# A change to a kernel

A Trainium2 kernel in Tile. Each change is traced through the code before it is run; then its result is given, and at the end why.

## The inputs

From the reference program:

~~~python
D_MODEL = 1024
BATCH = 1
SEQ = 512
DEPTH = 1
GRID_W = 64
CTX_LEN = 256
N_MOD = 6
EPS = 1e-6
NEG_INF = -1e30
D_MIX = D_MODEL
NA_HEAD_DIM = 64
D_NA = D_MIX // 2
NA_HEADS = D_NA // NA_HEAD_DIM
NA_WIN_H = 8
NA_WIN_W = 16
RPB_H = 2 * NA_WIN_H - 1
RPB_W = 2 * NA_WIN_W - 1
D_HY = D_MIX // 4
HY_ORDER = 2
HY_SHORT = 3
HY_EMB = 33
HY_FILT = 64
HY_FAST_DECAY = 0.3
HY_SLOW_DECAY = 1.5
HY_TARGET = 1e-2
D_CF = D_MIX - D_NA - D_HY
CF_KERNEL = 31
D_IN = 3 * D_NA + (HY_ORDER + 1) * D_HY + 2 * D_CF
N_EXPERTS = 16
EC_CAPACITY = 2
EXPERT_FF = 2 * D_MODEL
kernel_name = 'hybrid_na_hyena_conformer_ecmoe_dit'
~~~

The reference program's inputs, by name, type and shape:

~~~text
x: float32 [1, 512, 1024]
c: float32 [1, 1024]
ctx: float32 [1, 256, 1024]
c_ctx: float32 [1024]
w_mod: float32 [1, 1024, 6144]
b_mod: float32 [1, 6144]
norm1_g: float32 [1, 1024]
norm2_g: float32 [1, 1024]
w_in: float32 [1, 1024, 2816]
na_rpb: float32 [1, 8, 15, 31]
hy_short_w: float32 [1, 3, 768]
hy_short_b: float32 [1, 768]
hy_filt_w1: float32 [1, 33, 64]
hy_filt_b1: float32 [1, 64]
hy_filt_freq: float32 [1, 64]
hy_filt_w2: float32 [1, 64, 64]
hy_filt_b2: float32 [1, 64]
hy_filt_w3: float32 [1, 64, 1024]
hy_bias_d: float32 [1, 2, 256]
cf_dw_w: float32 [1, 31, 256]
cf_dw_b: float32 [1, 256]
cf_ln_g: float32 [1, 256]
cf_ln_b: float32 [1, 256]
w_out: float32 [1, 1024, 1024]
router_w: float32 [1, 1024, 16]
expert_w1: float32 [1, 16, 1024, 2048]
expert_w3: float32 [1, 16, 1024, 2048]
expert_w2: float32 [1, 16, 2048, 1024]
final_norm_g: float32 [1024]
~~~

## The kernel

This version passes the check below. Parts that the changes do not touch are left out, as marked.

~~~python
import math
from collections import deque
from contextlib import ExitStack
import concourse.bass as bass
import concourse.tile as tile
from concourse import mybir
from concourse._compat import with_exitstack
FT = mybir.dt.float32
FR = mybir.dt.float32r
I32 = mybir.dt.int32
U32 = mybir.dt.uint32
AF = mybir.ActivationFunctionType
OP = mybir.AluOpType
AX = mybir.AxisListType
PSUM = bass.MemoryType.PSUM
D = 1024
S = 512
NCTX = 256
E = 16
CAP = 64
FF = 2048
EPS = 1e-6
NU = 21
RPBW = 63
# ... lines 25 to 33 left out
for _name, _w in (("id", 128), ("mask", 96)):
    C1[_name] = slice(_n, _n + _w)
    _n += _w
C1N = _n
KB = [0, 8, 24, 32]
TYPE = [0, 1, 1, 2]
OFF = [15, 7, -1]
@with_exitstack
def hybrid_kernel(ctx: ExitStack, tc: tile.TileContext, a, out: bass.AP):
    nc = tc.nc
    small = ctx.enter_context(tc.tile_pool(name="small", bufs=1))
    big = ctx.enter_context(tc.tile_pool(name="big", bufs=NU))
    work = ctx.enter_context(tc.tile_pool(name="work", bufs=9))
    psum = ctx.enter_context(tc.tile_pool(name="psum", bufs=2, space=PSUM))
# ... lines 48 to 50 left out
    def U(name, dt=FT):
        used[0] += 1
        assert used[0] <= NU, name
        return big.tile([128, 2048], dt, name=name, tag="U")
    loads = deque()
    def pump(keep=0):
        while loads and loads[0] is not None and used[0] < NU - keep and len(ready) < limit[0]:
            loads.popleft()()
    def free(k=1, keep=0):
        used[0] -= k
        pump(keep)
    def free_only(k=1):
        used[0] -= k
    def psA(name="psA"):
        return psum.tile([128, 512], FT, name=name, tag="A", bufs=4)
    def psT(name="psT"):
        return psum.tile([128, 512], FT, name=name, tag="T", bufs=2)
    def psY(name="psY"):
        return psum.tile([128, 512], FT, name=name, tag="Y", bufs=2)
    def W(name="w", dt=FT):
        return work.tile([128, 514], dt, name=name, tag="w")[:, 0:512]
    mm = nc.tensor.matmul
    alt = [0]
    def copy(out_, in_):
        alt[0] ^= 1
        if alt[0]:
            nc.scalar.activation(out_, in_, AF.Copy)
        else:
            nc.vector.tensor_copy(out_, in_)
    p1 = small.tile([128, P1N], FT, name="p1")
    nc.scalar.dma_start(p1, a["p1"])
    c1 = small.tile([128, C1N], FT, name="c1")
    nc.scalar.dma_start(c1, a["c1"])
    ident = c1[:, C1["id"]]
    bmod = small.tile([32, 512], FT, name="bmod", tag="s2")
    nc.scalar.dma_start(bmod, a["bmod"])
    eps = small.tile([128, 1], FT, name="eps")
    nc.vector.memset(eps, EPS)
    ones = small.tile([128, 128], FT, name="ones")
    nc.vector.memset(ones, 1.0 / 256.0)
    g1bc = small.tile([128, D], FT, name="g1bc")
    A1 = small.tile([128, 2, 8], FT, name="A1")
    B1 = small.tile([128, 2, 8], FT, name="B1")
    A2 = small.tile([128, 8], FT, name="A2")
    B2 = small.tile([128, 8], FT, name="B2")
    rwA = small.tile([128, 8, 32], FT, name="rwA")
    nc.vector.memset(rwA, 0.0)
    rsum = small.tile([128, 16], FT, name="rsum")
# ... lines 99 to 102 left out
    rwB = small.tile([128, 16], FT, name="rwB")
    def small_t(name, n, dt=FT, bufs=4):
        return work.tile([128, n], dt, name=name, tag=name, bufs=bufs)
    def rsqrt_mean(dst, ss, n):
        v = small_t("rv", n)
        t = small_t("rt", n)
        y = small_t("ry", n, I32)
        nc.vector.tensor_scalar(v, ss, 1.0 / D, EPS, op0=OP.mult, op1=OP.add)
# ... lines 111 to 121 left out
    def load(key, src, view=lambda t: t):
        def go():
            t = U("ld")
            nc.sync.dma_start(view(t), src)
            ready[key] = t
        loads.append(go)
    def take(key):
        while key not in ready:
            assert loads and used[0] < NU, key
            go = loads.popleft()
            if go is not None:
                go()
        return ready.pop(key)
    def load_x(tag, i):
        def go():
            t = U("ld")
            nc.sync.dma_start(t.rearrange("p (b d) -> p b d", b=2), x[:, 2 * i:2 * i + 2])
            ready[tag, i] = t
        loads.append(go)
    v512 = lambda t: t.rearrange("p (k n) -> p k n", n=512)
    def load_dz():
        t = U("ld")
        nc.sync.dma_start(t[0:33, 1024:1536], a["zt"])
        nc.sync.dma_start(t[0:1, 1536:2048], a["drow"])
        nc.sync.dma_start(t[:, :1024].rearrange("p (j n) -> p j n", n=256),
                          a["decay"].rearrange("(j p) n -> p j n", p=128))
        ready["dz"] = t
    loads.append(load_dz)
    load_x("x", 0)
    def load_w3():
        t = U("ld")
        nc.sync.dma_start(t[0:64, :1024], a["fw3"])
        nc.sync.dma_start(t[64:128, :1024], a["fw3"])
        ready["fw3"] = t
    loads.append(load_w3)
    load_x("x", 1)
    def load_wm(g, k):
        c0 = 512 * ADA_C0[g]
        if g < 2:
            load(("wm", g, k), a["w_mod"][k * 128:(k + 1) * 128, c0:c0 + 2048])
        else:
            load(("wm", g, k), a["w_mod"][k * 256:(k + 1) * 256, c0:c0 + 1024].rearrange("(k p) n -> p k n", p=128),
                 lambda t: t.rearrange("p (k n) -> p k n", n=1024))
    ADA_C0 = [0, 4, 8, 10]
    def load_win(c, u):
        n, c0 = CH[c]
        w_in = a["w_in"][:, c0:c0 + n]
        kk = 2048 // n
        load(("win", c, u), w_in[u * kk * 128:(u + 1) * kk * 128].rearrange("(k p) n -> p k n", p=128),
             lambda t: t.rearrange("p (k n) -> p k n", n=n))
    CH = {"cf": (512, 2304), "hy0": (512, 1536), "hy1": (256, 2048), "q": (512, 0), "k": (512, 512), "v": (512, 1024)}
    for k in range(8):
        load_wm(0, k)
        if k == 3:
            load("dft", a["dft"].rearrange("(j p) f -> p j f", p=128), v512)
    load_win("cf", 0)
    load_win("cf", 1)
    load_wm(1, 0)
    load_win("hy1", 0)
    for k in range(1, 8):
        load_wm(1, k)
        if k == 3:
            load_win("hy0", 0)
        if k == 5:
            load("wf", a["wf"].rearrange("(j p) m f -> p j (m f)", p=128), lambda t: t.rearrange("p (j n) -> p j n", n=1024))
    load_win("hy0", 1)
    load("wi", a["wi"].rearrange("(j p) m t -> p j (m t)", p=128), v512)
    for k in range(4):
        load_wm(2, k)
    load("ctx", a["ctx"].rearrange("(j p) d -> p j d", p=128), lambda t: t.rearrange("p (k n) -> p k n", n=1024))
    for c in "qvk":
        if c != "q":
            loads.append(None)
        load_win(c, 0)
        load_win(c, 1)
    loads.append(None)
    for n in range(2):
        for u in range(2):
            load(("wo", n, u), a["w_out"][u * 512:(u + 1) * 512, n * 512:(n + 1) * 512].rearrange("(k p) n -> p k n", p=128),
                 v512)
    load_x("xr", 0)
    load_x("xr", 1)
    for e in range(E):
        for k in range(8):
            load(("w1", e, k), a["w1"][e, k * 128:(k + 1) * 128, :])
            load(("w3", e, k), a["w3"][e, k * 128:(k + 1) * 128, :])
        if e == 0:
            for k in range(4):
                load_wm(3, k)
        for j in range(8):
            load(("w2", e, j), a["w2"][e, j * 256:(j + 1) * 256].rearrange("(k p) n -> p k n", p=128),
                 lambda t: t.rearrange("p (k n) -> p k n", n=1024))
    def norm_rows(src, n, dst, ss, name):
        for i in range(n):
            nc.scalar.activation(dst[i], src[i], AF.Square, accum_out=ss[:, i:i + 1])
        rs = small.tile([128, n], FT, name=name)
        rsqrt_mean(rs, ss[:, :n], n)
        for i in range(n):
            nc.vector.tensor_scalar(dst[i], src[i], rs[:, i:i + 1], None, op0=OP.mult)
    xa = [take(("x", 0)), take(("x", 1))]
    ss = small.tile([128, 4], FT, name="ssx")
    xn = [U("xn0"), U("xn1")]
    pump(8)
    half = lambda t, i: t[:, i * D:(i + 1) * D]
    norm_rows([half(xa[b // 2], b % 2) for b in range(4)], 4, [half(xn[b // 2], b % 2) for b in range(4)], ss, "rsx")
    free_only(2)
    hr = [U("hr0"), U("hr1")]
    def transpose_rows(src, n, dst, ncol):
        for i in range(n):
            for k4 in range(2):
                p = psT("pT")
                for k in range(4):
                    nc.tensor.transpose(p[:, k * 128:(k + 1) * 128],
                                        src[i][:, (4 * k4 + k) * 128:(4 * k4 + k + 1) * 128], ident)
                copy(dst(k4, i), p.rearrange("p (k n) -> p k n", n=128) if n == 2 else
                     p.rearrange("p (k r c) -> p k r c", r=2, c=64))
    transpose_rows([half(xn[b // 2], b % 2) for b in range(4)], 4,
                   lambda k4, b: v512(hr[k4]).rearrange("p k (c r) -> p k r c", r=8)[:, :, 2 * b:2 * b + 2], 512)
    free_only(2)
    sc2 = small.tile([128, 2, 8], FT, name="sc2")
    nc.scalar.activation(sc2.rearrange("p v k -> p (v k)"), p1[:, 0:16], AF.Silu)
    SC = small.tile([128, 8, 32], FT, name="SC")
    nc.vector.tensor_copy(SC.rearrange("p k (v n) -> p v k n", v=2),
                          sc2[:, :, :, None].to_broadcast([128, 2, 8, 16]))
    dz = take("dz")
    fw3 = take("fw3")
    decay = dz[:, :1024].rearrange("p (j n) -> p j n", n=256)
    fb1, ffr, fb2 = (p1[:, P1["fb"].start + i:P1["fb"].start + i + 1] for i in range(3))
    TWO_PI = 2 * math.pi
    C_HI = 6.28125
    C_MID = float(int((TWO_PI - C_HI) * 2 ** 21)) / 2 ** 21
    C_LO = TWO_PI - C_HI - C_MID
    MAGIC = 12582912.0
    def filt_layer(dst, w, rhs, b):
        m = dst.shape[0]
        ps = psA("pF")
        mm(ps[0:m], w, rhs, start=True, stop=True)
        arg = W("arg")[0:m]
# ... lines 260 to 276 left out
    nc.scalar.activation(fw3s[:, 0:1024], fw3[:, 0:1024], AF.Copy)
    nc.gpsimd.tensor_sub(fw3s[:, 1024:2048], fw3[:, 0:1024], fw3s[:, 0:1024].bitcast(FT))
    free_only(1)
    hf = [U("hf0"), U("hf1")]
    hfv = [half(hf[j // 2], j % 2) for j in range(4)]
    def filt_out():
        for j in range(4):
            for n in range(2):
                ps = psA("pF")
                for q in range(2):
                    mm(ps, h2s[:, j * 128:(j + 1) * 128], fw3s[:, q * 1024 + n * 512:q * 1024 + (n + 1) * 512],
# ... lines 288 to 292 left out
        nc.vector.tensor_add(hfv[0][0:1, 0:512], hfv[0][0:1, 0:512], dz[0:1, 1536:2048])
        free_only(3)
        sm = U("sm")
        df = U("df")
        for j in range(4):
            nc.vector.tensor_add(v512(sm)[:, j], hfv[j][:, 0:512], hfv[j][:, 512:1024])
            nc.vector.tensor_sub(v512(df)[:, j], hfv[j][:, 512:1024], hfv[j][:, 0:512])
        free_only(2)
        return sm, df
    K = []
    def spectrum(sm, df):
        dft = v512(take("dft"))
        K.extend([U("K0"), U("K1")])
        for f in range(2):
            for ri, rhs in enumerate((sm, df)):
                pe, po = psA("pK"), psA("pK")
                for j in range(4):
                    c = ri * 256 + f * 128
                    mm(pe if j < 2 else po, dft[:, j, c:c + 128], v512(rhs)[:, j], start=(j % 2 == 0), stop=(j % 2 == 1))
                od = W("od")
                nc.scalar.activation(od, po, AF.Copy)
                nc.vector.tensor_add(v512(K[0])[:, 2 * f + ri], pe, od)
                nc.vector.tensor_sub(v512(K[1])[:, 2 * f + ri], pe, od)
        free_only(3)
    def adaln(g):
        ncol, c0 = ADA[g]
        ps = psY("pM")
        j0 = 2 if g == 3 else 0
        per = 2048 // (512 * ncol)
        for k in range(8):
            if k % per == 0:
                w = take(("wm", g, k // per)).rearrange("p (k j n) -> p k j n", k=per, n=512)
            for j in range(ncol):
                q = 32 * (j0 + j)
                mm(ps[q:q + 32], SC[:, k, :], w[:, k % per, j], start=(k == 0), stop=False)
            if k % per == per - 1:
                free_only(1)
                pump(ADA_KEEP[g])
                yield
        for j in range(ncol):
            q = 32 * (j0 + j)
            mm(ps[q:q + 32], ident[0:32, c0 + j:c0 + j + 1].to_broadcast([32, 32]), bmod, start=False, stop=True)
        row = W("mrow")
        pr = slice(32 * j0, 32 * (j0 + ncol))
        nc.scalar.activation(row[pr], ps[pr], AF.Copy)
        yield
        def bcast(dst, i, m):
            q = psY("pB")
            for j, r in enumerate(i):
                mm(q[m * j:m * j + m], ident[pr, r:r + 1].to_broadcast([32 * ncol, m]), row[pr], start=True, stop=True)
            copy(dst, q)
# ... lines 344 to 350 left out
        mT = work.tile([128, 4, 8], FT, name="mT", tag="mT", bufs=2)
# ... lines 352 to 354 left out
        def ab(dst, j, v, gain):
            d = dst.rearrange("p (j b) -> p j b", j=2)
            if gain is None:
                nc.vector.tensor_copy(d, m4[:, j:j + 2, v])
            else:
                nc.vector.scalar_tensor_tensor(d, m4[:, j:j + 2, v], 1.0, gain.rearrange("p (j b) -> p j b", j=2),
                                               op0=OP.add, op1=OP.mult)
# ... lines 362 to 378 left out
    ADA_KEEP = [6, 5, 5, 3]
    ADA = [(4, 0), (4, 4), (2, 8), (2, 10)]
    sm, df = filt_out()
    for _ in adaln(0):
        pass
    def modulate_split(src, n, v, name):
        nu = (8 * n) // 2048
        hi = [U(name + "h", FR) for _ in range(nu)]
        lo = [U(name + "l", FR) for _ in range(nu)]
        per = 2048 // n
        at = lambda t, k: t[k // per].rearrange("p (k n) -> p k n", n=n)[:, k % per]
        for k in range(8):
            nc.vector.tensor_scalar(src(k), src(k), A1[:, v, k:k + 1], B1[:, v, k:k + 1], op0=OP.mult, op1=OP.add)
            nc.scalar.activation(at(hi, k), src(k), AF.Copy)
            nc.vector.tensor_sub(at(lo, k), src(k), at(hi, k).bitcast(FT))
        return (lambda k: at(hi, k)), (lambda k: at(lo, k))
    hh, hl = modulate_split(lambda k: v512(hr[k // 4])[:, k % 4], 512, 0, "h")
    free_only(2)
    spectrum(sm, df)
    pump(6)
    def split(raw, keep):
        hi = U("wh", FR)
        lo = U("wl", FR)
        for i in range(4):
            s = slice(i * 512, (i + 1) * 512)
            nc.scalar.activation(hi[:, s], raw[:, s], AF.Copy)
            nc.gpsimd.tensor_sub(lo[:, s], raw[:, s], hi[:, s].bitcast(FT))
        free(1, keep)
        return hi, lo
    def mm3(ps, l, r, start, stop):
        mm(ps, l[0], r[0], start=start, stop=False)
        mm(ps, l[0], r[1], start=False, stop=False)
        mm(ps, l[1], r[0], start=False, stop=stop)
    mixh, mixl = {}, {}
    def mix_alloc(i):
        mixh[i] = U(f"mixh{i}", FR)
        mixl[i] = U(f"mixl{i}", FR)
    def mix_store(i, k, src):
        h = v512(mixh[i])[:, k]
        nc.scalar.activation(h, src, AF.Copy)
        nc.vector.tensor_sub(v512(mixl[i])[:, k], src, h.bitcast(FT))
    glu = U("glu")
    ycv = U("ycv")
    glt = [glu[:, i * 1024:i * 1024 + 542] for i in range(2)]
    yc = [v512(ycv)[:, i] for i in range(2)]
    tr = lambda t: t.rearrange("p (r c) -> p c r", r=8)
    cr = lambda t: t.rearrange("p (c r) -> p c r", r=8)
# ... lines 426 to 430 left out
    def evac_cf(m, ps):
        if m >= 2:
            sig[m - 2] = W("sig")
            nc.scalar.activation(sig[m - 2], ps, AF.Sigmoid)
        else:
            nc.vector.tensor_mul(tr(glt[m][:, 15:527]), cr(ps), cr(sig[m]))
    def conv_cf():
        for i in range(2):
            nc.vector.tensor_scalar(yc[i], glt[i][:, 0:512], cw[:, i, 0:1],
                                    p1[:, P1["cb"].start + i:P1["cb"].start + i + 1], op0=OP.mult, op1=OP.add)
            for j in range(1, 31):
                nc.vector.scalar_tensor_tensor(yc[i], glt[i][:, j:j + 512], cw[:, i, j:j + 1], yc[i],
                                               op0=OP.mult, op1=OP.add)
                if j % 2 == 0:
                    yield
    def ln_cf():
        ps = psY("pL")
# ... lines 448 to 450 left out
        for i in range(2):
            nc.vector.tensor_sub(yc[i], yc[i], ps)
            sq.append(W("sq"))
            nc.scalar.activation(sq[i], yc[i], AF.Square)
        yield
        ps = psY("pL")
        for i in range(2):
# ... lines 458 to 460 left out
        nc.scalar.activation(sd, ps, AF.Sqrt, bias=eps)
        nc.vector.reciprocal(rs, sd)
        for i in range(2):
# ... lines 464 to 467 left out
            mix_store(1, 2 + i, yc[i])
        free_only(2)
        yield
    sw = p1[:, P1["sw"]].rearrange("p (i k) -> p i k", i=6)
    hx = [None, None, None]
    def evac_hy(i, ps):
# ... lines 474 to 477 left out
        u = work.tile([128, 514], FT, name="u", tag="w")
        nc.vector.memset(u[:, 0:1], 0.0)
        nc.vector.memset(u[:, 513:514], 0.0)
        nc.scalar.activation(tr(u[:, 1:513]), cr(ps), AF.Copy)
        d = v512(hx[0])[:, i] if i < 4 else v512(hx[1])[:, i - 4]
        nc.vector.tensor_scalar(d, u[:, 1:513], sw[:, i, 1:2], p1[:, P1["sb"].start + i:P1["sb"].start + i + 1],
                                op0=OP.mult, op1=OP.add)
        nc.vector.scalar_tensor_tensor(d, u[:, 0:512], sw[:, i, 0:1], d, op0=OP.mult, op1=OP.add)
        nc.vector.scalar_tensor_tensor(d, u[:, 2:514], sw[:, i, 2:3], d, op0=OP.mult, op1=OP.add)
    def hyena():
        wf = take("wf").rearrange("p (j m f) -> p j m f", j=2, m=2)
        wi = take("wi").rearrange("p (j m t) -> p j m t", j=4, m=2)
        hz = v512(hx[1])
        zT = hx[1][:, 1024:2048].rearrange("p (m j c) -> p m j c", m=2, j=2)
        for o in range(2):
# ... lines 493 to 495 left out
            for i in range(2):
# ... lines 497 to 500 left out
                fold.append(f)
            yield
            for m in range(2):
                p = psT("pT")
# ... lines 505 to 508 left out
                copy(zT[:, m], p.rearrange("p (j c) -> p j c", j=2))
            yield
            Y = U("Y")
            Yv = Y.rearrange("p (f m c) -> p f m c", f=4, m=2)
            Kv = [k_.rearrange("p (f r o c) -> p f r o c", f=2, r=2, o=2)[:, :, :, o] for k_ in K]
            for f in range(4):
# ... lines 515 to 521 left out
                nc.vector.tensor_mul(tb, ps, Kv[f // 2][:, f % 2, 1:2].to_broadcast([128, 2, 256]))
                nc.gpsimd.tensor_sub(Yv[:, f, 0], ta[:, 0], tb[:, 1])
                nc.gpsimd.tensor_add(Yv[:, f, 1], ta[:, 1], tb[:, 0])
                yield
            yield
            for i in range(2):
                ps = psY("pH").rearrange("p (m t) -> p m t", m=2)
# ... lines 529 to 535 left out
                nc.vector.tensor_sub(cv[:, 511:255:-1], ps[:, 0], ym[:, 0:256])
                gate = v512(hx[0])[:, 2 * o + i]
                if o == 0:
                    nc.vector.tensor_mul(hz[:, i], cv, gate)
                else:
                    nc.vector.tensor_mul(cv, cv, gate)
                    mix_store(1, i, cv)
                yield
            free_only(1)
        free_only(6)
        pump(PKEEP[0])
    Q, KK, kv = [], [], {}
    HALF = [slice(0, 64), slice(64, 128)]
    def evac_q(m, ps):
        if m % 2 == 0:
            Q.append(U("Q", FR))
        for s in range(2):
            r, o = HALF[s], HALF[1 - s]
            c = slice((2 * (m % 2) + s) * 512, (2 * (m % 2) + s + 1) * 512)
            nc.scalar.activation(Q[-1][r, c], ps[r], AF.Copy, scale=-0.125)
            nc.vector.scalar_tensor_tensor(Q[-1][o, c], ps[r], -0.125, Q[-1][r, c].bitcast(FT), op0=OP.mult, op1=OP.subtract)
    def dup_k(hi, lo, ps):
        for s in range(2):
            r, o = HALF[s], HALF[1 - s]
            nc.scalar.activation(hi[s][r], ps[r], AF.Copy)
            nc.scalar.activation(hi[s][o], ps[r], AF.Copy)
            nc.vector.tensor_sub(lo[r], ps[r], hi[s][r].bitcast(FT))
    def evac_k(m, ps):
        t = KK[m]
        dup_k([t[:, 0:512], t[:, 512:1024]], t[:, 1024:1536], ps)
    def evac_v(b, ps):
        if b == 0:
            kv["v"] = U("v")
        copy(v512(kv["v"])[:, b], ps)
    PKEEP = [11]
    def project(c, ntile, evac, order=None, ctx_part=None, keep=0):
        n, _ = CH[c]
        pss = {}
        nu = 2 if n == 512 else 1
        kk = 8 // nu
        parts = []
        for u in range(nu):
            raw = take(("win", c, u))
            hi, lo = split(raw, keep)
            vw = lambda t: t.rearrange("p (k n) -> p k n", n=n)
            hi, lo = vw(hi), vw(lo)
            parts.append((hi, lo))
            for m in (order or range(ntile)):
                if u == 0:
                    pss[m] = psA("pP")
                for k in range(kk):
                    kg = u * kk + k
                    s = slice(m * 128, (m + 1) * 128)
                    st, sp = kg == 0, kg == 7
                    if c == "v":
                        mm3(pss[m], (hh(kg)[:, s], hl(kg)[:, s]), (hi[:, k], lo[:, k]), st, sp)
                    else:
                        mm3(pss[m], (hi[:, k, s], lo[:, k, s]), (hh(kg), hl(kg)), st, sp)
                if u == nu - 1:
                    evac(m, pss.pop(m))
                yield
            if ctx_part is None:
                free(2, keep)
        if ctx_part is not None:
            yield from ctx_part(parts)
            free(2 * nu, keep)
    def drive(main, *bg):
        bg = [b for b in bg if b is not None]
        for _ in main:
            for b in list(bg):
                if next(b, "end") == "end":
                    bg.remove(b)
        return bg
    def finish(*gens):
        for g in gens:
            for _ in g:
                pass
    ada1 = adaln(1)
    rest = drive(project("cf", 4, evac_cf, order=[2, 3, 0, 1], keep=5), ada1)
    conv = conv_cf()
    finish(ada1)
    ada2 = adaln(2)
    drive(project("hy1", 2, lambda m, ps: evac_hy(m + 4, ps), keep=5), ada2)
    hyg = hyena()
    drive(project("hy0", 4, evac_hy, keep=5), ada2, hyg)
    finish(ada2)
    def ctx_prep():
        cx = take("ctx")
        rows = [half(cx, i) for i in range(2)]
        cn = U("cn")
        cnr = [half(cn, i) for i in range(2)]
        ssc = small.tile([128, 2], FT, name="ssc")
        norm_rows(rows, 2, cnr, ssc, "rsc")
        free_only(1)
        yield
        hcr = U("hcr")
        v256 = hcr.rearrange("p (k n) -> p k n", n=256)
        transpose_rows(cnr, 2, lambda k4, i: v256[:, 4 * k4:4 * k4 + 4, 128 * i:128 * i + 128], 256)
        free_only(1)
        yield
        kv["hc"] = modulate_split(lambda k: v256[:, k], 256, 1, "hc")
        free_only(1)
        yield
    ctxp = ctx_prep()
    drive(project("q", 4, evac_q, keep=6), ctxp, hyg, hyg)
    finish(ctxp, hyg)
    def ctx_k(parts):
        ch, cl = kv["hc"]
        KK.extend([U("KK", FR) for _ in range(4)])
        kv["kcl"] = U("kcl", FR)[:, 0:1024].rearrange("p (m n) -> p m n", n=256)
        for m2 in range(2):
            ps = psA("pC").rearrange("p (m n) -> p m n", n=256)
            for mi in range(2):
                m = 2 * m2 + mi
                s = slice(m * 128, (m + 1) * 128)
                for kg in range(8):
                    hi, lo = parts[kg // 4]
                    mm3(ps[:, mi], (hi[:, kg % 4, s], lo[:, kg % 4, s]), (ch(kg), cl(kg)), kg == 0, kg == 7)
                t = KK[m]
                dup_k([t[:, 1536:1792], t[:, 1792:2048]], kv["kcl"][:, m], ps[:, mi])
    def ctx_v(parts):
        ch, cl = kv["hc"]
        for j in range(2):
            ps = psA("pC")
            s = slice(j * 128, (j + 1) * 128)
            for kg in range(8):
                hi, lo = parts[kg // 4]
                mm3(ps, (ch(kg)[:, s], cl(kg)[:, s]), (hi[:, kg % 4], lo[:, kg % 4]), kg == 0, kg == 7)
                if kg == 3:
                    yield
            copy(vc[:, j], ps)
            yield
    vc = U("vc")[:, 0:1024].rearrange("p (m n) -> p m n", n=512)
    drive(project("v", 4, evac_v, ctx_part=ctx_v, keep=6), conv, conv, conv)
    finish(conv)
    finish(ln_cf())
    vblk = lambda c: vv[:, c // 16] if c % 16 == 0 else vo[:, c // 16]
    mask = c1[:, C1["mask"]].rearrange("p (t n) -> p t n", t=3)
    rp = a["rpb"]
    TM = {}
    def build_tm(hp):
        TM[hp] = U("tm").rearrange("p (n w) -> p n w", w=256)
        nc.gpsimd.memset(TM[hp][:, 6], 0.0)
        for s in range(2):
            g = W("g")[:, 0:8 * RPBW]
            src = bass.AP(tensor=rp.tensor, offset=rp.offset + (2 * hp + s) * 15 * RPBW,
                          ap=[[1, 16], [RPBW, 8], [1, 7 * RPBW + 48]])
            nc.gpsimd.dma_start(g[:, 0:7 * RPBW + 48], src)
            gv = g.rearrange("p (r w) -> p w r", w=RPBW)
            for t in range(3):
                nc.gpsimd.tensor_sub(TM[hp][:, 2 * t + s].rearrange("p (j r) -> p j r", r=8),
                                     mask[:, t, :, None].to_broadcast([128, 32, 8]),
                                     gv[:, 46 - OFF[t]:(14 - OFF[t] if OFF[t] < 15 else None):-1, ::-1])
    parts = []
    for u in range(2):
        parts.append([t.rearrange("p (k n) -> p k n", n=512) for t in split(take(("win", "k", u)), 5)])
    ctx_k(parts)
    free_only(2)
    build_tm(0)
    for m in range(4):
        ps = psA("pP")
        s = slice(m * 128, (m + 1) * 128)
        for k in range(8):
            hi, lo = parts[k // 4]
            mm3(ps, (hi[:, k % 4, s], lo[:, k % 4, s]), (hh(k), hl(k)), k == 0, k == 7)
        evac_k(m, ps)
    loads.popleft()
    free(8, 5)
    vodd = U("vodd")
    vv = v512(kv["v"])
    vo = v512(vodd)
    for i in range(3):
        nc.gpsimd.dma_start(vo[0:64, i], vv[64:128, i])
        nc.gpsimd.dma_start(vo[64:128, i], vv[0:64, i + 1])
    mix_alloc(0)
    xr = []
    wov = {}
    def load_wo(n, u):
        hi, lo = split(take(("wo", n, u)), 6)
        wov[n, u] = (v512(hi), v512(lo))
    xblk = lambda b: xr[b // 2][:, (b % 2) * D:(b % 2 + 1) * D]
    tok = small.tile([128, 4], FT, name="tok")
    nc.gpsimd.iota(tok, pattern=[[128, 4]], base=0, channel_multiplier=1, allow_small_or_imprecise_dtypes=True)
    aff2 = small.tile([16, 256], FT, name="aff2")
    ssq = small.tile([128, 4, 2], FT, name="ssq")
    affT = small.tile([16, 512], FT, name="affT")
    rsT = small.tile([128, 4], FT, name="rsT")
    def scores(hp, b, s):
        r = HALF[s]
        qt, kk = Q[hp // 2], KK[hp]
        q0 = (2 * (hp % 2) + s) * 512 + 128 * b
        q = qt[:, q0:q0 + 128]
        k0 = 8 * KB[b]
        ps = psA("pS")
        mm(ps[:, 0:256], q, kk[:, s * 512 + k0:s * 512 + k0 + 256], start=True, stop=False)
        mm(ps[:, 0:256], q[r], kk[r, 1024 + k0:1024 + k0 + 256], start=False, stop=True)
        mm(ps[:, 256:512], q, kk[:, 1536 + 256 * s:1792 + 256 * s], start=True, stop=False)
        mm(ps[:, 256:512], q[r], kv["kcl"][r, hp], start=False, stop=True)
        p = W("P")
        i = 2 * TYPE[b] + s
        m2 = small_t("m2", 4, bufs=6)
        nc.vector.tensor_tensor_reduce(out=p.rearrange("p (a n) -> p a n", a=2), in0=ps.rearrange("p (a n) -> p a n", a=2),
                                       in1=TM[hp][:, i:7:6 - i], scale=1.0, scalar=3e38,
                                       op0=OP.add, op1=OP.min, accum_out=m2[:, 0:1])
        nc.scalar.activation(p, p, AF.Exp, scale=-1.0, bias=m2[:, 0:1], accum_out=m2[:, 1:2])
        nc.vector.reciprocal(m2[:, 2:3], m2[:, 1:2])
        nc.vector.tensor_scalar(p, p, m2[:, 2:3], None, op0=OP.mult)
        return p
    def ptrans(p):
        t = psT("pT")
        for i in range(4):
            nc.tensor.transpose(t[:, i * 128:(i + 1) * 128], p[:, i * 128:(i + 1) * 128], ident)
        pt = W("PT")
        copy(pt, t)
        return pt
    def av(b, hp, pts):
        ps = psY("pO")
        for i in range(4):
            for s in range(2):
                h = 2 * hp + s
                v = vblk(KB[b] + 16 * i) if i < 2 else vc[:, i - 2]
                mm(ps[64 * s:64 * s + 64, 0:128], v[:, 64 * h:64 * h + 64], pts[s][:, i * 128:(i + 1) * 128],
                   start=(i == 0), stop=(i == 3))
        h = tr(v512(mixh[0])[:, hp])[:, 16 * b:16 * b + 16]
        nc.scalar.activation(h, cr(ps[:, 0:128]), AF.Copy)
        nc.vector.tensor_sub(tr(v512(mixl[0])[:, hp])[:, 16 * b:16 * b + 16], cr(ps[:, 0:128]), h.bitcast(FT))
    def attention():
        ps = deque()
        pend = deque()
        steps = [(hp, b, s) for hp in range(4) for b in range(4) for s in range(2)]
        wos = deque([(0, 0), (0, 1), (1, 0), (1, 1)])
        for i in range(len(steps) + 2):
            if i < len(steps):
                hp, b, s = steps[i]
                if b == 0 and s == 0 and hp < 3:
                    build_tm(hp + 1)
                ps.append(scores(*steps[i]))
            if i >= 2:
                hp, b, s = steps[i - 2]
                pend.append(ptrans(ps.popleft()))
                if s == 1:
                    av(b, hp, [pend.popleft(), pend.popleft()])
                    if b == 3:
                        free(2 + hp % 2, 2)
                        load_wo(*wos.popleft())
                        if hp == 1:
                            xr.extend([take(("xr", 0)), take(("xr", 1))])
    def out_proj(n, b):
        ps = psA("pX")
        for i, k in enumerate((4, 5, 6, 7, 0, 1, 2, 3)):
            mm3(ps, [v512(m[k // 4])[:, k % 4, 128 * b:128 * b + 128] for m in (mixh, mixl)],
                [w[:, k % 4] for w in wov[n, k // 4]], i == 0, i == 7)
            yield
        s = slice(n * 512, (n + 1) * 512)
        t = W("t")
        nc.vector.tensor_mul(t, ps, g1bc[:, s])
        nc.vector.tensor_add(xblk(b)[:, s], xblk(b)[:, s], t)
        nc.scalar.activation(t, xblk(b)[:, s], AF.Square, accum_out=ssq[:, b, n:n + 1])
    xTr = {}
    def x_rows(b, k4):
        p = psT("pT")
        for k in range(4):
            nc.tensor.transpose(p[:, k * 128:(k + 1) * 128], xblk(b)[:, (4 * k4 + k) * 128:(4 * k4 + k + 1) * 128], ident)
        xTr[b, k4] = W("xT")
        copy(xTr[b, k4], p)
    def route(b):
        s1 = small_t("s1", 1)
        nc.vector.tensor_add(s1, ssq[:, b, 0:1], ssq[:, b, 1:2])
        rs = rsT[:, b:b + 1]
        rsqrt_mean(rs, s1, 1)
        x_rows(b, 1)
        yield
        pl = psY("pR")
        for k4 in range(2):
            for k in range(4):
                mm(pl[32 * k:32 * k + 32, 0:128], rwA[:, 4 * k4 + k], xTr[b, k4][:, k * 128:(k + 1) * 128],
                   start=(k4 == 0), stop=(k4 == 1))
        lt = W("lt")[:, 0:128]
        nc.scalar.activation(lt, pl[:, 0:128], AF.Copy)
        yield
        p2 = psY("pR")
        mm(p2[:, 0:16], lt, rsum, start=True, stop=True)
        lg = small_t("lg", 16)
        nc.vector.scalar_tensor_tensor(lg, p2[:, 0:16], rs, rwB, op0=OP.mult, op1=OP.add)
        mx = small_t("mx", 1)
        nc.vector.tensor_reduce(out=mx, in_=lg, axis=AX.X, op=OP.min)
        ex = small_t("ex", 16)
        sm_ = small_t("sme", 2)
        nc.scalar.activation(ex, lg, AF.Exp, scale=-1.0, bias=mx, accum_out=sm_[:, 0:1])
        nc.vector.reciprocal(sm_[:, 1:2], sm_[:, 0:1])
        nc.vector.tensor_scalar(ex, ex, sm_[:, 1:2], None, op0=OP.mult)
        yield
        p3 = psY("pR")
        nc.tensor.transpose(p3[0:16, 0:128], ex, ident)
        nc.vector.tensor_copy(affT[:, 128 * b:128 * b + 128], p3[0:16, 0:128])
    def modulate2(dst, src, k):
        alt[0] ^= 1
        if alt[0]:
            nc.scalar.activation(dst, src, AF.Identity, scale=A2[:, k:k + 1], bias=B2[:, k:k + 1])
        else:
            nc.vector.tensor_scalar(dst, src, A2[:, k:k + 1], B2[:, k:k + 1], op0=OP.mult, op1=OP.add)
    vals = small.tile([16, 2, CAP], FT, name="vals")
    idxf = small.tile([16, 2, CAP], FT, name="idxf")
    lv = [small.tile([16, CAP], FT, name=f"lv{i}") for i in range(2)]
    li = [small.tile([16, CAP], U32, name=f"li{i}") for i in range(2)]
    lf = [small.tile([16, CAP], FT, name=f"lf{i}") for i in range(2)]
    def best(i, t0, t1):
        src, nxt = affT[:, t0:t1], aff2[0:16, 0:t1 - t0]
        todo = None
        for r in range(CAP // 8):
            s = slice(8 * r, 8 * r + 8)
            nc.vector.max(lv[i][:, s], src)
            if todo is not None:
                nc.vector.max_index(*todo)
            todo = (li[i][:, s], lv[i][:, s], src)
            if r < CAP // 8 - 1:
                nc.vector.match_replace(out=nxt, in_to_replace=lv[i][:, s], in_values=src, imm_value=-1.0)
            src, nxt = nxt, src
        nc.vector.max_index(*todo)
        nc.vector.tensor_scalar(lf[i], li[i], float(t0), None, op0=OP.add)
    attention()
    free(4, 2)
    limit[0] = 99
    pump(2)
    def steps(g, at):
        for i, _ in enumerate(g):
            for other in at.get(i, ()):
                next(other, None)
    def one(f, *args):
        f(*args)
        yield
    PE = {mybir.EngineType.PE}
    first = [out_proj(n, b) for b in range(2) for n in range(2)]
    for g in first:
        for _ in range(7):
            next(g)
    rt = [route(b) for b in range(4)]
    left = lambda b: one(x_rows, b, 0)
    with tc.manual_schedule(engines={mybir.EngineType.PE}):
        finish(*first)
        steps(out_proj(0, 2), {1: [left(0)], 2: [rt[0]], 3: [left(1)], 4: [rt[1]], 5: [rt[0]], 6: [rt[1]], 7: [rt[0]]})
        steps(out_proj(0, 3), {0: [rt[1]], 3: [rt[0]], 4: [rt[1]], 5: [left(2)]})
        free(4, 0)
        steps(out_proj(1, 2), {3: [left(3)]})
        steps(out_proj(1, 3), {3: [rt[2]], 5: [rt[2]], 7: [rt[2]]})
        next(rt[3])
        finish(rt[2], rt[3])
    free(8, 1)
    best(0, 0, 256)
    best(1, 256, 512)
    sel = small.tile([16, CAP], FT, name="sel")
    bc = lambda t: t[:, None, :].to_broadcast([16, 2, CAP])
    rv = lambda t: t[:, ::-1]
    nc.vector.tensor_tensor(sel, lv[0], rv(lv[1]), op=OP.is_ge)
    nc.vector.tensor_sub(lf[0], lf[0], rv(lf[1]))
    nc.vector.tensor_mul(sel, sel, lf[0])
    nc.vector.tensor_tensor(idxf, bc(sel), rv(lf[1])[:, None, :].to_broadcast([16, 2, CAP]), op=OP.add)
    nc.vector.tensor_tensor(vals, bc(lv[0]), rv(lv[1])[:, None, :].to_broadcast([16, 2, CAP]), op=OP.max)
    pi = psY("pI")
    nc.tensor.transpose(pi[:, 0:16], idxf.rearrange("e a b -> e (a b)"), ident[0:16, 0:16])
    nc.tensor.transpose(pi[:, 16:32], vals.rearrange("e a b -> e (a b)"), ident[0:16, 0:16])
    ig = small.tile([128, 32], FT, name="ig")
    nc.vector.tensor_copy(ig, pi[:, 0:32])
    def gather(i):
        pb = psY("pB")
        for s in range(2):
            mm(pb[:, 64 * s:64 * s + 64], ident[0:16, 2 * i + s:2 * i + s + 1].to_broadcast([16, 128]), idxf[:, 0],
               start=True, stop=True)
        g = W("ohg")
        for b in range(4):
            nc.vector.tensor_scalar(g[:, 128 * b:128 * b + 128], pb[:, 0:128], tok[:, b:b + 1], rsT[:, b:b + 1],
                                    op0=OP.is_equal, op1=OP.mult)
        yield
        for k4 in range(2):
            p = psT("pT")
            for k in range(4):
                for b in range(4):
                    mm(p[:, k * 128:(k + 1) * 128], xblk(b)[:, (4 * k4 + k) * 128:(4 * k4 + k + 1) * 128],
                       g[:, b * 128:(b + 1) * 128], start=(b == 0), stop=(b == 3))
                modulate2(xT[:, 4 * k4 + k], p[:, k * 128:(k + 1) * 128], 4 * k4 + k)
                yield
    def scatter(e, yg, oh):
        for c in range(4):
            for h in range(2):
                pr = slice(64 * h, 64 * h + 64)
                ps = psT("pZ")
                mm(ps, oh[pr, 128 * c:128 * c + 128], yg[pr], start=True, stop=True)
                s = slice(512 * h, 512 * h + 512)
                nc.vector.tensor_add(ablk(c)[:, s], (ablk if e else xblk)(c)[:, s], ps)
    iota, g2h = g1bc[:, 0:512], g1bc[:, 512:1024]
    nc.gpsimd.iota(iota, pattern=[[1, 512]], base=0, channel_multiplier=0, allow_small_or_imprecise_dtypes=True)
    xhU = U("xh")
    xT = half(xhU, 0).rearrange("p (k n) -> p k n", k=8)
    hT = half(xhU, 1).rearrange("p (f n) -> p f n", f=16)
    first = gather(0)
    next(first)
    nc.gpsimd.dma_start(p1[0:8, 0:128], a["fng"].rearrange("(r p) -> r p", p=128))
    prev = None
    acc = []
    ablk = lambda b: half(acc[b // 2], b % 2)
    def base(c, h):
        mm(z[c][h], ident, ablk(c)[:, 512 * h:512 * h + 512], start=True, stop=False)
    for e in range(E):
        if e == E - 1:
            ctx.enter_context(tc.manual_schedule(engines={mybir.EngineType.PE}))
        cs = slice(64 * (e % 2), 64 * (e % 2) + 64)
        last = e == E - 1
        oh = W("oh", FR if last else FT)
        nc.vector.tensor_scalar(oh, iota, ig[:, e:e + 1], None, op0=OP.is_equal)
        pa = [psA("pa") for _ in range(4)]
        for k in range(8):
            if e == 0:
                next(first)
            w1, w3 = take(("w1", e, k)), take(("w3", e, k))
            for f in range(4):
                s = slice(512 * f, 512 * f + 512)
                mm(pa[f][0:64], xT[:, k, cs], w1[:, s], start=(k == 0), stop=(k == 7))
                mm(pa[f][64:128], xT[:, k, cs], w3[:, s], start=(k == 0), stop=(k == 7))
            free(2, 2 if e == 1 and k < 2 else 0)
            if k == 1 and prev is not None:
                if e == 1:
                    acc = [U("acc0"), U("acc1")]
                scatter(*prev)
            if last and k == 6:
                for h in range(2):
                    p = psT("pB")
# ... lines 962 to 964 left out
                    copy(fg[:, 512 * h:512 * h + 512], p)
            if last and k == 4:
                fg = half(U("fg"), 0)
        au = [W("au") for _ in range(4)]
        for f in range(4):
            copy(au[f], pa[f])
        if e % 2 == 1 and e + 1 < E:
            finish(gather(e // 2 + 1))
            if e + 3 == E:
                free_only(2)
        if last:
            z = [[psA("z"), psA("z")] for c in range(2)]
        for f in range(4):
            if last:
# ... lines 979 to 983 left out
            sl = work.tile([128, 4, 64], FT, name="sl", tag="sl", bufs=2)
# ... lines 985 to 988 left out
        py = psY("py")
        for j in range(8):
            w2 = take(("w2", e, j))
            for i in range(2):
                f = 2 * j + i
                for h in range(2):
                    mm(py[64 * h:64 * h + 64], hT[:, f], w2[:, i * 1024 + 512 * h:i * 1024 + 512 * h + 512],
                       start=(f == 0), stop=(f == 15))
            free(1, 0)
            if last and j in (2, 5):
                base(2, j // 3)
        if e == 0:
# ... lines 1001 to 1008 left out
    for h in range(2):
        r, o, cs = HALF[h], HALF[1 - h], slice(512 * h, 512 * h + 512)
        copy(ys[r, cs], yg[r])
        nc.vector.tensor_sub(ys[o, cs], yg[r], ys[r, cs].bitcast(FT))
# ... lines 1013 to 1015 left out
    for c in range(4):
# ... lines 1017 to 1022 left out
        nc.vector.tensor_add(s1, s2[:, 0:1], s2[:, 1:2])
        sd, v, r0, t, rs = (small_t(i, 1) for i in ("rv", "rt", "mx", "rv", "r1"))
        nc.scalar.activation(sd, s1, AF.Sqrt, scale=1.0 / D, bias=eps)
        nc.vector.tensor_scalar(v, s1, -0.5 / D, -0.5 * EPS, op0=OP.mult, op1=OP.add)
# ... lines 1027 to 1029 left out
        for h in range(2):
            s = slice(512 * h, 512 * h + 512)
            nc.vector.scalar_tensor_tensor(o[:, s], z[c][h], rs, fg[:, s], op0=OP.mult, op1=OP.mult)
            nc.sync.dma_start(out[128 * c:128 * c + 128, s], o[:, s])
# ... lines 1034 to 1094 left out
_OUTS = [((512, 1024), 'float32')]
def kernel(**inputs):
# ... lines 1097 to 1105 left out
    for name, v in host.items():
        v = _np.ascontiguousarray(v)
        arrays[f"in_{name}_dram"] = v
        args[name] = nc.dram_tensor(f"in_{name}_dram", v.shape, _mybir.dt.from_np(v.dtype), kind="ExternalInput").ap()
    shape, dtype = _OUTS[0]
    o = nc.dram_tensor("out_0_dram", shape, _mybir.dt.from_np(_np.dtype(dtype)), kind="ExternalOutput").ap()
# ... lines 1112 to 1116 left out
~~~

## The check

Each version is built for the chip and then run in the instruction-level simulator with its race detector on. The run must end, and the outputs must be finite and agree with the reference within bounds. A version can fail by a data race, a semaphore race, a deadlock, NaN or inf, wrong values, a read of memory that it has not written, or a refusal by the build. The simulator fills memory that was never written with NaN and refuses most reads of bytes that still belong to an earlier tile. Tile gives a tile its slot at its first write; tiles of one tag take their slots in the order in which the code first writes them, while other ready work may be reordered; a deadlock over slots is found when the kernel is built.

## Change 1, to the kernel above

~~~diff
--- before.py
+++ after.py
@@ -195,12 +195,13 @@
         load_win(c, 0)
         load_win(c, 1)
     loads.append(None)
-    for n in range(2):
-        for u in range(2):
+    for u in (1, 0):
+        for n in range(2):
             load(("wo", n, u), a["w_out"][u * 512:(u + 1) * 512, n * 512:(n + 1) * 512].rearrange("(k p) n -> p k n", p=128),
                  v512)
-    load_x("xr", 0)
-    load_x("xr", 1)
+            if u and not n:
+                load_x("xr", 0)
+                load_x("xr", 1)
     for e in range(E):
         for k in range(8):
             load(("w1", e, k), a["w1"][e, k * 128:(k + 1) * 128, :])
@@ -568,6 +569,7 @@
             kv["v"] = U("v")
         copy(v512(kv["v"])[:, b], ps)
     PKEEP = [11]
+    PK = [2, 4, 2, 1]
     def project(c, ntile, evac, order=None, ctx_part=None, keep=0):
         n, _ = CH[c]
         pss = {}
@@ -692,15 +694,25 @@
     ctx_k(parts)
     free_only(2)
     build_tm(0)
-    for m in range(4):
-        ps = psA("pP")
-        s = slice(m * 128, (m + 1) * 128)
-        for k in range(8):
-            hi, lo = parts[k // 4]
-            mm3(ps, (hi[:, k % 4, s], lo[:, k % 4, s]), (hh(k), hl(k)), k == 0, k == 7)
-        evac_k(m, ps)
     loads.popleft()
-    free(8, 5)
+    pump()
+    wov = {}
+    def load_wo(n, u, keep):
+        hi, lo = split(take(("wo", n, u)), keep)
+        wov[n, u] = (v512(hi), v512(lo))
+    pss = [psA("pP") for _ in range(4)]
+    for u in range(2):
+        for m in range(4):
+            s = slice(m * 128, (m + 1) * 128)
+            for k in range(4):
+                hi, lo = parts[u]
+                mm3(pss[m], (hi[:, k, s], lo[:, k, s]), (hh(4 * u + k), hl(4 * u + k)), u + k == 0, u + k == 4)
+            if u:
+                evac_k(m, pss[m])
+        if u == 0:
+            free_only(2)
+            load_wo(0, 1, 2)
+    free(6, 4)
     vodd = U("vodd")
     vv = v512(kv["v"])
     vo = v512(vodd)
@@ -708,11 +720,17 @@
         nc.gpsimd.dma_start(vo[0:64, i], vv[64:128, i])
         nc.gpsimd.dma_start(vo[64:128, i], vv[0:64, i + 1])
     mix_alloc(0)
-    xr = []
-    wov = {}
-    def load_wo(n, u):
-        hi, lo = split(take(("wo", n, u)), 6)
-        wov[n, u] = (v512(hi), v512(lo))
+    def out_part(n):
+        for b in range(4):
+            ps = psA("pX")
+            for k in range(4):
+                mm3(ps, [v512(m[1])[:, k, 128 * b:128 * b + 128] for m in (mixh, mixl)],
+                    [w[:, k] for w in wov[n, 1]], k == 0, k == 3)
+                yield
+            s = slice(n * 512, (n + 1) * 512)
+            t = W("t")
+            nc.vector.tensor_mul(t, ps, g1bc[:, s])
+            nc.gpsimd.tensor_add(xblk(b)[:, s], xblk(b)[:, s], t)
     xblk = lambda b: xr[b // 2][:, (b % 2) * D:(b % 2 + 1) * D]
     tok = small.tile([128, 4], FT, name="tok")
     nc.gpsimd.iota(tok, pattern=[[128, 4]], base=0, channel_multiplier=1, allow_small_or_imprecise_dtypes=True)
@@ -763,28 +781,37 @@
         ps = deque()
         pend = deque()
         steps = [(hp, b, s) for hp in range(4) for b in range(4) for s in range(2)]
-        wos = deque([(0, 0), (0, 1), (1, 0), (1, 1)])
+        parts = [out_part(0), out_part(1)]
+        build_tm(1)
         for i in range(len(steps) + 2):
             if i < len(steps):
-                hp, b, s = steps[i]
-                if b == 0 and s == 0 and hp < 3:
-                    build_tm(hp + 1)
                 ps.append(scores(*steps[i]))
+            if i < 16:
+                next(parts[0])
+            elif i < 32:
+                next(parts[1])
             if i >= 2:
                 hp, b, s = steps[i - 2]
                 pend.append(ptrans(ps.popleft()))
                 if s == 1:
                     av(b, hp, [pend.popleft(), pend.popleft()])
                     if b == 3:
-                        free(2 + hp % 2, 2)
-                        load_wo(*wos.popleft())
-                        if hp == 1:
-                            xr.extend([take(("xr", 0)), take(("xr", 1))])
+                        free(2 + hp % 2, PK[hp])
+                        if hp < 2:
+                            build_tm(hp + 2)
+                        if hp in (1, 2):
+                            load_wo(hp - 1, 0, 2)
+            if i == 15:
+                finish(parts[0])
+                free_only(2)
+                load_wo(1, 1, 2)
+        finish(parts[1])
+        free(4, 2)
     def out_proj(n, b):
         ps = psA("pX")
-        for i, k in enumerate((4, 5, 6, 7, 0, 1, 2, 3)):
-            mm3(ps, [v512(m[k // 4])[:, k % 4, 128 * b:128 * b + 128] for m in (mixh, mixl)],
-                [w[:, k % 4] for w in wov[n, k // 4]], i == 0, i == 7)
+        for k in range(4):
+            mm3(ps, [v512(m[0])[:, k, 128 * b:128 * b + 128] for m in (mixh, mixl)],
+                [w[:, k] for w in wov[n, 0]], k == 0, k == 3)
             yield
         s = slice(n * 512, (n + 1) * 512)
         t = W("t")
@@ -853,10 +880,11 @@
             src, nxt = nxt, src
         nc.vector.max_index(*todo)
         nc.vector.tensor_scalar(lf[i], li[i], float(t0), None, op0=OP.add)
+    xr = [take(("xr", 0)), take(("xr", 1))]
     attention()
-    free(4, 2)
+    free(4, 1)
     limit[0] = 99
-    pump(2)
+    pump(1)
     def steps(g, at):
         for i, _ in enumerate(g):
             for other in at.get(i, ()):
@@ -867,20 +895,19 @@
     PE = {mybir.EngineType.PE}
     first = [out_proj(n, b) for b in range(2) for n in range(2)]
     for g in first:
-        for _ in range(7):
+        for _ in range(3):
             next(g)
     rt = [route(b) for b in range(4)]
     left = lambda b: one(x_rows, b, 0)
     with tc.manual_schedule(engines={mybir.EngineType.PE}):
         finish(*first)
-        steps(out_proj(0, 2), {1: [left(0)], 2: [rt[0]], 3: [left(1)], 4: [rt[1]], 5: [rt[0]], 6: [rt[1]], 7: [rt[0]]})
-        steps(out_proj(0, 3), {0: [rt[1]], 3: [rt[0]], 4: [rt[1]], 5: [left(2)]})
-        free(4, 0)
-        steps(out_proj(1, 2), {3: [left(3)]})
-        steps(out_proj(1, 3), {3: [rt[2]], 5: [rt[2]], 7: [rt[2]]})
+        steps(out_proj(0, 2), {1: [left(0)], 2: [rt[0]], 3: [left(1)]})
+        steps(out_proj(1, 2), {0: [rt[1]], 1: [rt[0]], 2: [rt[1]], 3: [rt[0]]})
+        steps(out_proj(0, 3), {0: [rt[1]], 1: [rt[0]], 2: [rt[1], left(2)]})
+        steps(out_proj(1, 3), {0: [left(3)], 1: [rt[2]], 2: [rt[2]]})
         next(rt[3])
         finish(rt[2], rt[3])
-    free(8, 1)
+    free(6, 1)
     best(0, 0, 256)
     best(1, 256, 512)
     sel = small.tile([16, CAP], FT, name="sel")
~~~

### Trace

1. The hunks, in order.
- Load queue: the order after the last `None` becomes wo(0,1), xr0, xr1, wo(1,1), wo(0,0), wo(1,0), all in tag U.
- `PK = [2, 4, 2, 1]`: pump reserves.
- K projection: split in two halves over four open `psA` tiles, with `load_wo(0, 1, 2)` between the halves; the last release is `free(6, 4)`.
- `out_part(n)`: new; uses mix 1, `wov[n, 1]`, `psA`, `W("t")`, `g1bc` and xr.
- `attention`: the `build_tm` calls move, out_part is interleaved and the frees change.
- `out_proj`: k 0..3 of mix 0 only.
- `xr` is taken before attention; then `free(4, 1)` and `pump(1)`.
- PE manual section: new tables for four-yield generators; `free(6, 1)`.

2. U count at the K block (limit 21). Live after `ln_cf`: hh/hl 4, hc 2, mix1 2, Q 2, v, vc = 12. Taking and splitting k0 gives 15, the free gives 14, and the pump loads k1 for 15. Splitting k1 leaves 16. KK (4) and kcl make 21. `free_only(2)` for hc gives 19, and tm0 gives 20. `loads[0]` is then the third `None`, since k0 and k1 have left the queue, so `loads.popleft()` removes the barrier. `pump()` sees 20 < 21 and loads wo(0,1): 21. The assertion `used[0] <= NU` holds.

3. K accumulation flags. The start test `u + k == 0` is true only at u=0, k=0. The stop test `u + k == 4` is met only at u=1, k=3, because k stops at 3. Each m has its own `psA` tile, one bank each, and there are four for tag A with bufs=4. The pC tiles of `ctx_k` were evacuated by `dup_k` earlier in the code. Operand `hi[:, k, s]` comes from `parts[u]` and pairs with `hh(4*u+k)`, which matches the former k // 4 and k % 4. The groups compute the same sums.

4. Is `parts[0]` really dead at `free_only(2)`? Its readers are `ctx_k` and the u=0 trips, all earlier. Count 19; `load_wo(0,1,2)` adds hi and lo for 21 and frees raw for 20; pump(2) needs < 19 and loads nothing. The slots that the split needs are released by u=0 matmuls, which need nothing later. After u=1, `free(6, 4)` covers parts[1] (2) and hh/hl (4): 14. The pump takes xr0, xr1 and wo(1,1) to 17. The initial `limit` is in a left-out line; were it smaller, `take` would issue the load itself. vodd gives 18, mix0 20.

5. Attention slots by hand. `build_tm(1)`: 21. Listing them: xr 2, wo01 2, raw wo11 1, mix1 2, mix0 2, Q 2, KK 4, kcl, v, vc, vodd, tm 2 = 21. Mix 0 is first written at i=3 and still has its slot.
- i=9: hp 0 is done, `free(2, 2)` drops KK0 and tm0: 19, no pump; tm2: 20. The last reader of both was scores at i=7.
- i=15: wo01 freed: 18; splitting wo11 goes to 20, then 19.
- i=17: `free(3, 4)` drops Q0, KK1, tm1: 16; the pump loads wo(0,0): 17; tm3: 18; the split peaks at 20, ends at 19.
- i=25: `free(2, 2)`: 17; the pump loads wo(1,0) and w1(0,0): 19; the split peaks at exactly 21, ends at 20.
- i=33: `free(3, 1)`: 17, pump up to 20. `free(4, 2)` for wo11 and mix1: 16, pump up to 19. `free(4, 1)` for v, vc, vodd, kcl: 15, pump up to 20.
No released tile has a later reader, so these slot waits point backwards only.

6. Is each tm ready in time? tm1 is built before i=0 and read from i=8; tm2 is built at i=9, read from i=16; tm3 is built at i=17, read from i=24. `TM[hp]` always names a tile written earlier.

7. Generator trips. `out_part` yields 4 x 4 = 16 times. i=0..15 makes 16 calls, the last stopping after b=3, k=3; `finish(parts[0])` at i=15 emits the last multiply and add. `parts[1]` is first entered at i=16, after `wov[1, 1]` was stored at i=15. Its 16 calls end at i=31, and the rest is finished after the loop. There is no StopIteration and no missing key.

8. Can tag A deadlock? At i=0 the first writes are s0 then X0; then s1, s2, s3, s4, and only after s4 does the call at i=4 emit X0's reader. A strict rotation over four slots would give s4 the slot of X0. Tile allocates from a free pool instead, and s1's slot comes free through its `tensor_tensor_reduce`, already in the code. Peak need is one X plus the scores in flight.

9. Tag w has 9 slots. In attention: at most three P, two PT, one g and one t live together, 7. `W("t")` is released by the Pool add, which depends on nothing newer. In the manual section four xT, one or two lt and one or two t stay within 9.

10. Operands of the new add: `nc.gpsimd.tensor_add(xblk(b)[:, s], xblk(b)[:, s], t)` has only SBUF operands. The Trainium skill's PSUM page forbids GpSimd any PSUM operand; the PSUM read here is the VectorE multiply, with one PSUM input, which is allowed. `g1bc` should be filled by adaln(1), whose body is partly left out; `finish(ada1)` precedes this code, and the printed tail of the old version read it likewise only after that point. `xr` is bound before `attention()` runs, so the closure resolves.

11. Values. Mix 1 holds k 4..7, and wo u=1 holds rows 512..1023, so `v512(m[1])[:, k]` pairs with `wov[n, 1][:, k]`. `out_proj` adds mix 0 with u=0 onto the same xblk, then squares into ssq, so ssq sees both parts. The sum is now rounded twice instead of once: an fp32-sized change, though top-k near-ties make it a small risk. Mix 1 is complete through `finish(hyg)` and `ln_cf`.

12. PE manual section. `first` generators get 3 of 4 calls and are then finished; four A tiles are open, which fits. out_proj(0,2): left0, rt0 (x_rows 0,1), left1. out_proj(1,2): rt1 (x_rows 1,1), rt0 (pl reads xTr[0,0] and [0,1], both made), rt1 (pl), rt0 (p2). out_proj(0,3): rt1 (p2), rt0 (p3), rt1 (p3), left2 with block 2 complete. out_proj(1,3): left3 reads columns 0..511, finished by out_proj(0,3); rt2 gets x_rows then pl. `next(rt[3])` follows the end of out_proj(1,3), so columns 512..1023 and ssq of block 3 exist. Both are then finished. Every transpose follows its source in PE order. Tag Y order pl0, pl1, p2, p2, p3, p3 needs only earlier evacuations; tag T likewise.

13. End count: `free(6, 1)` drops wo00, wo10 and mix0 (6), 20 to 14, then the pump goes to 20 (xr 2 plus 18 weights); `xhU` makes 21. This leaves the expert loop the state it had before, with the weights in the same queue order.

14. Weighing. No fault was found with certainty. The riskiest new access is the exact fill of 21 U slots, at mix 0's first write and at the i=25 split; step 5's releases of already finished tiles close it. Next is the A tile held across scores, closed by the free pool. What remains is rounding near router ties. The forecast is that the version will pass.

Verdict before the run: it passes the check (chance of passing: 87 in 100).

### Result

The version passed the check.

## Why change 1 passed

A near version deadlocked:

~~~text
DeadlockException: Deadlock detected!
Tile ld_3229 (needed by I-3230, InstDMACopy from kernel.py::125) is waiting for a slot of tag 'U' of pool 'big' (bufs=21); all of that tag's slots are held by ld_1861, ld_1863, ld_2639, ld_2839, ld_2841, ld_2843, ld_2848, ld_2850, ld_2852, ld_2854, ld_2856, ld_2858, ld_2860, ld_2862, ld_3215, ld_3217, ld_3219, ld_3221, ld_3223, ld_3225, ld_3227.
If the tiles on a line above must be live at the same time, raise bufs= for their tag or give some of them another tag.
  line 1139, in kernel: with _tile.TileContext(nc, schedule_with_timeline_sim=True) as tc:
~~~

From that version to this one:

~~~diff
--- before.py
+++ after.py
@@ -908,5 +908,5 @@
         next(rt[3])
         finish(rt[2], rt[3])
-    free(8, 1)
+    free(6, 1)
     best(0, 0, 256)
     best(1, 256, 512)
~~~

The change could most easily break at the slot count handed back before the experts. `pump` loads while `used[0] < NU - keep`, so too large a release issues loads that have no real slot.

Before `free(6, 1)` the count is 20: two xr tiles, mix 0 (2), `wov[0, 0]` and `wov[1, 0]` (4), and 12 expert weights. Mix 1 and `wov[1, 1]` were already returned by `free(4, 2)` in `attention`, and `wov[0, 1]` at i=15. Only six tiles remain to be released. That leaves 14; the pump makes six loads and stops at 20, and `xhU` takes slot 21.

The near version's `free(8, 1)` drops the count to 12 while 14 tiles are live, so the pump makes eight loads. The message fits: the seven holders ld_3215 to ld_3227 plus the waiting ld_3229 are eight, and 14 older tiles hold the rest. The older ones are likely xr and 12 weights. The expert weights among them are released by expert matmuls, which read `xT` in `xhU`; that tile is first written after these loads, so none of these expert weights frees a slot. The rule comes from the task's statement on first-write order and from the message: a U tile waits until a holder is released.

On a chip. No chip run of this version is shown, and a pass in the simulator leaves that open.

The trace in hindsight. The forecast was right. Step 13 decided it: 20 less 6 is 14, the pump reaches 20, and `xhU` makes 21; the recount agrees, as do the counts in steps 2, 4 and 5. Step 9 is false in "one g": `build_tm` calls `W("g")` once for each `s`, so two can be in flight and its total of 7 becomes 8, still within 9. Step 14 ranked the fills during attention above this release, although the near run broke at the release. The pass settles the rounding doubt of step 11 for these inputs and the tag A doubt of step 8, which leaned on the builder's free-pool allocation. Step 10 rested on the partly left-out `adaln`, and step 4 on the left-out initial `limit`.

To carry over. When a change moves releases earlier in a kernel that prefetches by a hand-kept slot count, recount every later `free` against the tiles still live, and check that the tile its consumers need first still gets a slot.
